# A change to a kernel

A Trainium2 kernel in raw Bass. Each change is traced through the code before it is run; then its result is given, and at the end why.

## The inputs

From the reference program:

~~~python
D_MODEL = 1024
BATCH = 1
SEQ = 512
DEPTH = 2
GRID_W = 64
CTX_LEN = 256
D_MIX = D_MODEL
D_RWKV = D_MIX // 4
RWKV_HEAD_DIM = 64
RWKV_HEADS = D_RWKV // RWKV_HEAD_DIM
DECAY_LORA = 64
ICL_LORA = 64
D_CONV = D_MIX // 4
CONV_WIDTH = 3
D_ATTN = D_MIX // 2
DIFF_HEAD_DIM = 64
DIFF_V_DIM = 2 * DIFF_HEAD_DIM
DIFF_HEADS = D_ATTN // DIFF_V_DIM
Q_BLOCK = 128
ROPE_THETA = 10000.0
ROPE_AXIS_DIM = DIFF_HEAD_DIM // 2
NORM_EPS = 1e-6
RWKV_GN_EPS = 64e-5
IN_SPLITS = (D_RWKV, D_RWKV, D_RWKV, DECAY_LORA, DECAY_LORA, ICL_LORA, ICL_LORA, D_RWKV,
             D_CONV, D_CONV, D_CONV, D_CONV,
             D_ATTN, D_ATTN, D_ATTN, D_ATTN)
D_IN = 4 * D_RWKV + 2 * DECAY_LORA + 2 * ICL_LORA + 4 * D_CONV + 4 * D_ATTN
CHUNK = 64
N_LEFT_CHUNKS = 8
BAND = (N_LEFT_CHUNKS + 1) * CHUNK
HEAD_DIM = 64
N_HEADS_A = 8
N_HEADS_B = 8
A_W = N_HEADS_A * HEAD_DIM
B_W = N_HEADS_B * HEAD_DIM
MIX_W = A_W + B_W
REL_CLIP = 256
LRU_WIDTH = D_MODEL
LRU_BLOCKS = 4
CONV_WIDTH_2 = 4
def setup_inputs(seed=0):
    out = dict(first_inputs(seed))
    for name, value in second_inputs(seed + 1).items():
        if name != "x":
            out[name + "_2"] = value
    return out
def setup_inputs(seed=0):
    import zlib
    import numpy as np
    out = dict(_drawn_inputs(seed))
    spreads = {}
    factors = {'rwkv_w_up': 5.761,
     'rwkv_ln_g': 3.906,
     'rwkv_ln_b': 30.235,
     'diff_subln_g': 2.734,
     'rg_b_a_2': 58.555,
     'rg_b_i_2': 27.394}
    for name, (base, spread) in spreads.items():
        noise = np.random.default_rng([zlib.crc32(name.encode()), seed]).standard_normal(out[name].shape)
        drawn = base * np.exp(spread * noise) if base else spread * noise
        out[name] = __import__('jax').numpy.asarray(drawn.astype(out[name].dtype))
    for name, factor in factors.items():
        out[name] = (out[name] * factor).astype(out[name].dtype)
    return out
~~~

## The kernel

This version passes the check below. Parts that the changes do not touch are left out, as marked.

~~~python
import itertools
import math
from contextlib import ExitStack
import numpy as np
import concourse.bass as bass
from concourse import mybir
ALU = mybir.AluOpType
ACT = mybir.ActivationFunctionType
AXX = mybir.AxisListType.X
F32 = mybir.dt.float32
F32R = mybir.dt.float32r
P = 128
# ... lines 13 to 15 left out
TOK = SEQ + CTX
# ... lines 17 to 32 left out
    at, out = start, {}
# ... lines 34 to 39 left out
def constant_columns():
    cols, parts = {}, []
    def put(name, a):
        cols[name] = (sum(p.shape[1] for p in parts), a.shape[1])
# ... lines 44 to 53 left out
        before = t[:, None] < s[None, :] if d == 0 else t[:, None] > s[None, :]
# ... lines 55 to 73 left out
    return cols, np.concatenate(parts, 1)
CONST_AT, _CONST = constant_columns()
NCONST = _CONST.shape[1]
def build_program(nc, t, out):
    with ExitStack() as ctx:
# ... lines 79 to 105 left out
        def arena(name, shape, dt=F32, off=0):
            size = int(np.prod(shape[1:])) * 4
            assert off + size <= arena_size, (name, off + size, arena_size)
            return place(name, shape, dt, at=at_a + off)
# ... lines 110 to 113 left out
        K1 = 1024
# ... lines 115 to 120 left out
        PW = [ctx.enter_context(nc.psum_tensor(f"PW{i}", [P, 1024], F32)) for i in range(4)]
# ... lines 122 to 129 left out
        class Signal:
            def __init__(self, name, total):
                self.sem, self.base = S(name), totals.get(name, 0)
                totals[name] = self.base + total
            def at(self, n):
                return self.base + n
# ... lines 136 to 170 left out
        def sp_stage(sp, st):
            def do(i, last):
                for u, (v, k0, kb, c0, cstep, o, first, fin) in enumerate(st["body"]):
                    g = i * st["U"] + (st["g0"] + u)
                    wait_pos(sp, S("w_split"), g - 1)
                    sp.dma_start(wraw[:, u % 2, 0:kb, :], v[:, k0:k0 + kb, bass.ds(i * cstep + c0, P)]) \
                        .then_inc(S(f"w_landed{u % 2}"), 16)
            run_turns(sp, st, do)
        def hi_part(act, i, st, u, desc):
# ... lines 180 to 184 left out
            act.activation(whi[:, slot, 0:kb, :], wraw[:, slot, 0:kb, :], ACT.Copy).then_inc(S("w_hi"), 1)
        def lo_part(dve, i, st, u, desc):
# ... lines 187 to 190 left out
            dve.tensor_tensor(wlo[:, slot, 0:kb, :], wraw[:, slot, 0:kb, :], whi[:, slot, 0:kb, :].bitcast(F32),
                              ALU.subtract).then_inc(S("w_split"), 1)
        def in_spare(st, i, u):
            return "spare" in st and isinstance(i, int) and i == 1 and u == 0
        def split_and_evac(eng, which, part, st):
            def do(i, last):
                if "tail" in st and last:
                    st["tail"][which](eng, st)
                    return
                for u, desc in enumerate(st["body"]):
# ... lines 201 to 205 left out
                    if "beside" in st and which in st["beside"]:
                        st["beside"][which](eng, i * st["U"] + u)
                    o = desc[5]
                    if desc[7] and st["outs"][o][0] == which:
# ... lines 210 to 216 left out
                    if desc[7] and which == "dve" and "after" in st:
                        st["after"](eng, i, o)
                    if desc[7] and which == "act" and "after_act" in st:
                        st["after_act"](eng, i, o)
            run_turns(eng, st, do)
            if which == "dve" and "after_dve" in st:
                st["after_dve"](eng)
        def pe_ramp(pe, st, ramp, accs, rhs, n):
# ... lines 225 to 231 left out
            for k in range(8):
                pe.wait_ge(ramp.rounded.sem, ramp.rounded.at(k + 1))
# ... lines 234 to 243 left out
        def pe_stage(pe, st):
            def do(i, last):
# ... lines 246 to 248 left out
                if "ramp" in st and isinstance(i, int) and i == 0:
                    for _ in pe_ramp(pe, st, st["ramp"], [PW[o][:, 0:st["ntok"]] for o in range(2)], st["rhs"], st["ntok"]):
                        pass
                    return
                for u, (v, k0, kb, c0, cstep, o, first, fin) in enumerate(st["body"]):
# ... lines 254 to 281 left out
        class Dense:
            def __init__(self, name, units, rhs, ready=None, split_next=True, first=None, spare=None):
# ... lines 284 to 293 left out
                self.full = Signal("seg_full", sum(not s[4] for s in self.segs))
                self.free = [Signal(f"seg_free{b}", (n + 1 - b) // 2) for b in range(2)]
# ... lines 296 to 312 left out
            def pe_two_parts(self, e):
# ... lines 314 to 331 left out
                for _ in range(self.chunks(0) + self.chunks(1) - 8):
                    yield
            def pe_ramp(self, e):
# ... lines 335 to 348 left out
                for _ in range(self.chunks(0) + self.chunks(1) - 8):
                    yield
            def evacuated(self, u, j=0):
                i = self.where[u, j]
                return self.free[i % 2].sem, self.free[i % 2].at(i // 2 + 1)
# ... lines 354 to 412 left out
        def spin(e, i, count):
            for _ in range(count):
# ... lines 415 to 418 left out
        def to(dest, func=ACT.Copy, ntok=None):
# ... lines 420 to 455 left out
        def sp_rows(sp):
            def rows(i, at, ap, n):
                sp.dma_start(VR[at:at + n, i, :], ap).then_inc(S("vec_rows"), 16)
                n_rows[0] += 16
            for l in range(DEPTH):
                r = LROW
                one = lambda name, a: rows(l, r[name], a.rearrange("(k p) -> k p", p=P), a.shape[0] // P)
# ... lines 463 to 475 left out
            rows(2, b["rg_conv_w"], t["rg_conv_w_2"][0, :, 0].rearrange("j (k p) -> (j k) p", p=P), 32)
            rows(2, b["rg_conv_b"], t["rg_conv_b_2"][0].rearrange("(k p) -> k p", p=P), 8)
            rows(2, b["b_a"], t["rg_b_a_2"][0].rearrange("j (k p) -> (j k) p", p=P), 8)
            rows(2, b["b_i"], t["rg_b_i_2"][0].rearrange("j (k p) -> (j k) p", p=P), 8)
            rows(2, b["lam"], t["rg_lambda_2"][0].rearrange("(k p) -> k p", p=P), 8)
            for n, key in (("mix_pre", "norm_mix_pre_2"), ("mix_post", "norm_mix_post_2"),
                           ("ffn_pre", "norm_ffn_pre_2"), ("ffn_post", "norm_ffn_post_2")):
                rows(2, b[n], t[key].rearrange("l (k p) -> (l k) p", p=P), 16)
# ... lines 484 to 496 left out
        rooted, low_done = Signal("pre_rounded", NB), Signal("pre_low", NB)
# ... lines 498 to 515 left out
        def act_mod_rows(act, i):
# ... lines 517 to 519 left out
            act.activation(mrow[:, i % 2, :], bank(4 + i % 2), ACT.Copy).then_inc(S("mod_rows"), 1)
# ... lines 521 to 577 left out
        def dve_inputs(dve):
# ... lines 579 to 613 left out
            def low(b):
                dve.wait_ge(rooted.sem, rooted.at(b + 1))
                dve.tensor_tensor(hlo[:, b, :], htmp[:, b % 2, :], hhi[:, b, :].bitcast(F32), ALU.subtract) \
# ... lines 617 to 630 left out
        def dve_lambdas(dve):
            dve.wait_ge(S("lam_exps"), 1)
            for l in range(DEPTH):
                init = 0.8 - 0.6 * math.exp(-0.3 * l)
                dve.tensor_tensor(sm[:, 8 + l:9 + l], sm[:, 4 + 2 * l + 1:4 + 2 * l + 2],
                                  sm[:, 4 + 2 * l:4 + 2 * l + 1], ALU.subtract)
                dve.drain()
                dve.tensor_scalar(sm[:, 8 + l:9 + l], sm[:, 8 + l:9 + l], init, None, ALU.subtract)
# ... lines 639 to 664 left out
        def act_inputs(act):
# ... lines 666 to 691 left out
            def rounded(b):
                act.wait_ge(S("h_scaled"), b + 1)
                act.activation(hhi[:, b, :], htmp[:, b % 2, :], ACT.Copy).then_inc(rooted.sem, 1)
            for b in range(2):
                rounded(b)
            for i in range(2, 4):
                act_mod_rows(act, i)
            for b in range(2, NB):
                rounded(b)
# ... lines 701 to 713 left out
        def stream_phase(*sts, before=(), pe=None, dve=None, act=None):
# ... lines 715 to 717 left out
            def engine(which, stage, after):
                def run(e):
                    for part in before:
                        if which in part:
                            part[which](e)
# ... lines 723 to 736 left out
        def squares_beside(name, m, place_at, make_stage):
            ring = place_at(f"msq_{name}", [P, 2, TOK], 0)
            total = place_at(f"msum_{name}", [P, TOK], 6 * K1)
            added, squared = Signal("squares_added", NB - 1), Signal("squares_made", NB)
            def ev(eng, i, o, acc):
# ... lines 742 to 744 left out
                eng.activation(ring[:, o, 0:w], acc, ACT.Square).then_inc(squared.sem, 1)
                d = m[:, bass.ds(i * 2 + o, 1), 0:w].rearrange("p a n -> p (a n)")
                return eng.activation(d, acc, ACT.Copy)
            st = make_stage(ev)
            def add(eng, i, o):
# ... lines 750 to 753 left out
                eng.tensor_tensor(total[:, 0:w], total[:, 0:w], ring[:, o, 0:w], ALU.add)
# ... lines 755 to 761 left out
            def all_but_last(e):
# ... lines 763 to 765 left out
                if "summed" in st:
                    e.wait_ge(squared.sem, squared.at(NB))
                    e.matmul(PW[2][:, 0:SEQ], ones, ring[:, 1, 0:SEQ], start=False, stop=True).then_inc(st["summed"].sem, 1)
            st["after_pe"] = all_but_last
            st["squares"] = ring, total, added
            st["squared"] = squared
            return st, ring[:, 1, :], dict(dve=zero, act=table)
# ... lines 773 to 776 left out
        def post_norm(name, m, last, ntok, gcol):
            segs = SEGS[ntok]
            _, root, rstd, tmp = norm_buffers("post" + name)
            summed, rooted, xnew = (Signal(f"post_{n_}", c) for n_, c in (("summed", 1), ("rooted", 1), ("x", NB)))
# ... lines 781 to 803 left out
        class Edge:
            CUT = ((0, SEQ), (SEQ, TOK))
            def __init__(self, name, m, gpost, gpre, shift):
# ... lines 807 to 809 left out
                self.multiplied, self.ctx_squared, self.ctx_added = (
                    Signal("edge_multiplied", 2), Signal("squares_made", 2), Signal("squares_added", 1))
                self.branch_squared = stages[-1]["squared"]
                self.summed1, self.rooted1, self.xnew = (Signal(f"post_{n_}", c) for n_, c in (
                    ("summed", 2), ("rooted", 2), ("x", 2 * NB)))
                self.made, self.summed, self.rooted, self.scaled, self.rounded, self.low = (
                    Signal(f"pre_{n_}", c) for n_, c in (("squares", 2 * NB), ("summed", 2 * NB), ("rooted", 2),
                                                         ("scaled", 2 * NB), ("rounded", 2 * NB), ("low", 2 * NB)))
            def squares(self, n):
                return self.branch_squared.sem, self.branch_squared.at(NB - 2 + n)
            def pe_tail(self, e, st):
                i, (rhi, rlo) = st["iters"] - 1, st["rhs"]
                ring, total, added = st["squares"]
# ... lines 823 to 851 left out
            def act_tail(self, a, st):
                i = st["iters"] - 1
                ring, total, added = st["squares"]
                def out(u, s):
                    s0, s1 = self.CUT[s]
                    a.activation(ring[:, u, s0:s1], PW[u][:, s0:s1], ACT.Square).then_inc(self.branch_squared.sem, 1)
                    return a.activation(self.m[:, 2 * i + u, s0:s1], PW[u][:, s0:s1], ACT.Copy)
# ... lines 859 to 877 left out
            def dve_tail(self, v, st):
                i = st["iters"] - 1
                ring, total, added = st["squares"]
                def add(s, signal):
                    s0, s1 = self.CUT[s]
                    v.wait_ge(*self.squares(2 * s + 1))
                    v.tensor_tensor(total[:, s0:s1], total[:, s0:s1], ring[:, 0, s0:s1], ALU.add)
# ... lines 885 to 929 left out
            def act_round(self, a, s, b):
                s0, s1 = self.CUT[s]
                a.wait_ge(self.scaled.sem, self.scaled.at(NB * s + b + 1))
                a.activation(hhi[:, b, s0:s1], self.tmp[:, b % 2, s0:s1], ACT.Identity, bias=self.shift(b, s)) \
                 .then_inc(self.rounded.sem, 1)
            def dve_low(self, v, s, b):
                s0, s1 = self.CUT[s]
                v.wait_ge(self.rounded.sem, self.rounded.at(NB * s + b + 1))
                v.scalar_tensor_tensor(out=hlo[:, b, s0:s1], in0=self.tmp[:, b % 2, s0:s1], scalar=self.shift(b, s),
                                       in1=hhi[:, b, s0:s1].bitcast(F32), op0=ALU.add, op1=ALU.subtract).then_inc(self.low.sem, 1)
            def ready(self, k):
                return self.low.sem, self.low.at(k + 1)
            def first(self, k):
                return self.rounded.sem, self.rounded.at(k + 1)
# ... lines 944 to 947 left out
            def act(self, a, st):
# ... lines 949 to 955 left out
                a.activation(self.spare[0], wraw[:, 0], ACT.Copy).then_inc(S("w_hi"), 1)
                self.act_root1(a, 1)
            def dve(self, v, st):
                for _ in self.lat:
# ... lines 960 to 968 left out
                v.tensor_tensor(self.spare[1], wraw[:, 0], self.spare[0].bitcast(F32), ALU.subtract).then_inc(S("w_split"), 1)
        def pre_norm(name, ntok, gcol, shift, xnew=None, into=None):
# ... lines 971 to 974 left out
            made, summed, rooted, scaled, rounded, low_done = (
                Signal(f"pre_{n_}", c) for n_, c in (("squares", NB), ("summed", NB), ("rooted", 1),
                                                     ("scaled", NB), ("rounded", NB), ("low", NB)))
            def act(a):
# ... lines 979 to 988 left out
                for b in range(NB):
# ... lines 990 to 992 left out
                    ins.then_inc(rounded.sem, 1)
# ... lines 994 to 1000 left out
            def dve(v):
                def low(b):
                    v.wait_ge(rounded.sem, rounded.at(b + 1))
                    for s, (s0, s1) in enumerate(segs):
                        ins = v.scalar_tensor_tensor(out=to_lo[:, b, s0:s1], in0=tmp[:, b % 2, s0:s1], scalar=shift(b, s),
                                                     in1=to_hi[:, b, s0:s1].bitcast(F32), op0=ALU.add, op1=ALU.subtract)
# ... lines 1007 to 1019 left out
        class Ramp:
            def __init__(self, name, m, gpost, gpre, into):
# ... lines 1022 to 1027 left out
                (self.summed1, self.rooted1, self.xnew, self.squared, self.summed,
                 self.rounded, self.low, self.rooted) = (Signal(n_, c) for n_, c in (
# ... lines 1030 to 1046 left out
            def act(self, a, st):
                a.wait_ge(self.summed1.sem, self.summed1.at(1))
                inverse_root(a, self.root1, self.work, self.halves(PW[2][:, 0:SEQ]), D, epsc[:, 0:1]).then_inc(self.rooted1.sem, 1)
                for b in range(NB):
                    a.wait_ge(self.xnew.sem, self.xnew.at(b + 1))
                    a.activation(self.into[0][:, b, 0:SEQ], xT[:, b, 0:SEQ], ACT.Identity, scale=self.gpre(b)) \
                     .then_inc(self.rounded.sem, 1)
# ... lines 1054 to 1056 left out
                if "spare" in st:
                    a.wait_ge(S("w_landed0"), (st["g0"] // 2 + 1) * 16 + 16)
                    a.activation(st["spare"][0][:], wraw[:, 0], ACT.Copy).then_inc(S("w_hi"), 1)
                a.wait_ge(self.summed.sem, self.summed.at(NB))
                inverse_root(a, self.rstd, self.work, self.halves(PW[3][:, 0:SEQ]), D, epsc[:, 0:1]).then_inc(self.rooted.sem, 1)
            def dve(self, v, st):
# ... lines 1063 to 1073 left out
                if "spare" in st:
                    v.wait_ge(S("w_hi"), st["g0"] + 3)
                    v.tensor_tensor(st["spare"][1][:], wraw[:, 0], st["spare"][0][:].bitcast(F32), ALU.subtract).then_inc(S("w_split"), 1)
                v.wait_ge(self.rooted.sem, self.rooted.at(1))
            def dve_low(self, v, b):
                v.wait_ge(self.rounded.sem, self.rounded.at(b + 1))
                v.scalar_tensor_tensor(out=self.into[1][:, b, 0:SEQ], in0=xT[:, b, 0:SEQ], scalar=self.gpre(b),
                                       in1=self.into[0][:, b, 0:SEQ].bitcast(F32), op0=ALU.mult, op1=ALU.subtract) \
# ... lines 1082 to 1084 left out
        def split_mix(ntok):
            hr, low_done = Signal("mix_rounded", NB), Signal("mix_low", NB)
            def act(a):
                for b in range(NB):
                    a.activation(hhi[:, b, 0:ntok], mix[:, b, 0:ntok], ACT.Copy).then_inc(hr.sem, 1)
            def dve(v):
                for b in range(NB):
                    v.wait_ge(hr.sem, hr.at(b + 1))
                    v.tensor_tensor(hlo[:, b, 0:ntok], mix[:, b, 0:ntok], hhi[:, b, 0:ntok].bitcast(F32),
                                    ALU.subtract).then_inc(low_done.sem, 1)
            return dict(act=act, dve=dve, ready=lambda k: (low_done.sem, low_done.at(k + 1)))
        def conv_mixer(l, full, before, late=None):
# ... lines 1097 to 1104 left out
            units = [dict(w=kview(t["w_in"][l]), k0=0, kb=8, col=C_CONV + P * j, segs=SEGS[n],
                          evac=put(j, ACT.Silu if j >= 6 else ACT.Copy)) for hp in range(2) for j in (2 + hp, 4 + hp, hp, 6 + hp)]
            dense = Dense(f"conv{l}", units, (hhi, hlo), ready=before[-1]["ready"] if late else edge.ready,
                          **({} if late else dict(first=edge.first, spare=edge.spare)))
            def evacuated(v, i):
                for j in range(len(units[i]["segs"])):
                    v.wait_ge(*dense.evacuated(i, j))
            def dve_conv(v, hp):
                evacuated(v, 4 * hp)
                evacuated(v, 4 * hp + 1)
# ... lines 1115 to 1126 left out
            def dve_gated(v, hp):
                evacuated(v, 4 * hp + 2)
                v.tensor_tensor(y[:, 0:n], y[:, 0:n], cb[:, hp, 0:n], ALU.mult)
                v.drain()
                evacuated(v, 4 * hp + 3)
# ... lines 1132 to 1144 left out
            for i in range(8):
                for c in range(dense.chunks(i)):
# ... lines 1147 to 1153 left out
                    if late and c == 10:
                        order.append(("rows", MFIRST + i))
# ... lines 1156 to 1163 left out
            def pe_program(e):
# ... lines 1165 to 1170 left out
                for name, i in order:
                    if name == "unit":
                        next(units_, None)
                    elif name == "rows":
# ... lines 1175 to 1179 left out
            def act_program(a):
# ... lines 1181 to 1186 left out
                for name, i in order:
                    if name == "unit":
                        next(units_, None)
                    elif name == "rows":
# ... lines 1191 to 1231 left out
        def attention(l, full):
            n = TOK if full else SEQ
            w = kview(t["w_in"][l])
            q, k, vch, vtok = (arena(f"a{n_}{l}", [P, 2, TOK], off=6 * j * K1) for j, n_ in enumerate("qkvt"))
            z = arena(f"az{l}", [P, 4, TOK], off=24 * K1)
            pr = arena(f"apr{l}", [P, 2, 2, TOK], off=36 * K1)
            AT = arena(f"aAT{l}", [P, NT, 512], off=48 * K1)
# ... lines 1239 to 1244 stand in the diff
            HS = 6 if full else 4
            steps = [(h, qt) for h in range(4) for qt in range(HS)]
            ns = len(steps)
            def keys(i):
                return (SEQ, 2) if steps[i][1] >= 4 else (0, NT)
            def put(dest, h):
                return lambda a, s0, s1, acc: a.activation(dest[:, h, s0:s1], acc, ACT.Copy)
            def ringed(dest, h, sig, count):
                def ev(a, s0, s1, acc):
                    if h >= 2 and s0 == 0:
                        a.wait_ge(sig.sem, sig.at(count))
                    return a.activation(dest[:, h % 2, s0:s1], acc, ACT.Copy)
# ... lines 1257 to 1259 left out
            sc_, mx, ex, cb_, tr, at, vt, vk, pv, osq, osum, ort, omix, roped = (
                Signal(f"attn_{nm}", c) for nm, c in (
                    ("scores", 2 * ns), ("max", 2 * ns), ("exps", 2 * ns), ("combined", ns), ("turned", ns2),
                    ("AT", ns2), ("vturn", 8), ("vtok", 8), ("out", nf), ("out_read", nf), ("sums", nf), ("root", nf),
                    ("normed", nf), ("roped", 8)))
            units = []
            for h in range(4):
                for j, (dest, c0, m) in enumerate(((q, C_AQ, n), (k, C_AK, TOK), (vch, C_AV, TOK))):
                    ev = ringed(dest, h, *((sc_, 2 * HS * (h - 1)), (sc_, 2 * HS * (h - 1)), (vt, 2 * (h - 1)))[j])
                    units.append(dict(w=w, k0=0, kb=8, col=c0 + P * h, segs=SEGS[m], evac=ev))
# ... lines 1270 to 1272 left out
            def evacuated(e, u):
                for j in range(len(units[u]["segs"])):
                    e.wait_ge(*dense.evacuated(u, j))
            def final_of(h, is_ctx):
                return 2 * h + is_ctx if full else h
            def turns_before(i):
                return sum(1 if steps[x][1] >= 4 else 2 for x in range(i))
            def pe_scores(e, i):
# ... lines 1281 to 1296 stand in the diff
                nk = keys(i)[1]
                return (range(0, min(4, nk)), range(4, nk))[half]
            def pe_turn(e, i, half):
                kts = part(i, half)
                if not kts:
                    return
                e.wait_ge(cb_.sem, cb_.at(i + 1))
# ... lines 1304 to 1309 left out
            def pe_vturn(e, h, half):
                if half == 0:
                    evacuated(e, 3 * h + 2)
# ... lines 1313 to 1338 left out
            def act_exps(a, i):
# ... lines 1340 to 1342 left out
                for j in range(2):
                    a.wait_ge(mx.sem, mx.at(2 * i + j + 1))
                    a.activation(pr[:, i % 2, j, 0:nk * P], Sc[j][:, 0:nk * P], ACT.Exp, scale=scale,
                                 bias=st[:, 2 + j:3 + j], accum_out=st[:, 4 + j:5 + j]).then_inc(ex.sem, 1)
            def act_at(a, i, half):
                h, qt = steps[i]
# ... lines 1349 to 1352 left out
                if qt in (0, 4) and half == 0 and h:
                    a.wait_ge(pv.sem, pv.at(final_of(h - 1, qt == 4) + 1))
                A, qq = (ATc, qt - 4) if qt >= 4 else (AT, qt)
                m = len(kts)
                a.activation(A[:, kts[0]:kts[0] + m, qq * P:(qq + 1) * P],
                             bank(6)[:, 0:m * P].rearrange("p (a b) -> p a b", b=P), ACT.Copy).then_inc(at.sem, 1)
            def act_vtok(a, h, half):
# ... lines 1360 to 1362 left out
                c0, c1 = ((0, 512), (512, TOK))[half]
                a.activation(vtok[:, h % 2, c0:c1], bank(7)[:, 0:c1 - c0], ACT.Copy).then_inc(vk.sem, 1)
            def act_out(a, h, is_ctx):
# ... lines 1366 to 1370 left out
                a.activation(osb[:, 0, 0:w], bank(7)[:, 0:w], ACT.Copy)
# ... lines 1372 to 1377 left out
            def dve_max(v, i):
                w = keys(i)[1] * P
                for j in range(2):
                    v.wait_ge(sc_.sem, sc_.at(2 * i + j + 1))
                    v.reduce_max(st[:, j:j + 1], Sc[j][:, 0:w], AXX)
# ... lines 1383 to 1402 left out
            def dve_rope(v, h, which):
                x = (q, k)[which][:, h % 2, 0:SEQ]
                v.wait_ge(*dense.evacuated(3 * h + which))
                v.stream_shuffle(rot[:, 0, :], x, [j ^ 16 for j in range(32)])
                v.tensor_tensor(rot[:, 1, :], x, cc("cos"), ALU.mult)
                v.drain()
                v.tensor_tensor(rot[:, 0, :], rot[:, 0, :], cc("sin"), ALU.mult)
# ... lines 1410 to 1415 stand in the diff
                    return {5: [("values", h, 0)], 0: [("sums", h - 1, 0)], 1: [("values", h - 1, 1)],
                            2: [("sums", h - 1, 1)], 3: [("vturn", h, 0)], 4: [("vturn", h, 1)]}[x]
                return {1: [("values", h - 1, 0)], 2: [("sums", h - 1, 0)], 3: [("vturn", h, 0), ("vturn", h, 1)],
                        0: []}[x]
            def real(job):
                return 0 <= job[1] < 4
            per_slot = [0] * (ns + 4)
            at_chunk = {}
            done = sum(dense.chunks(u) for u in range(3))
            lead = done
            for h in range(4):
                nxt = range(3 * (h + 1), 3 * (h + 2)) if h < 3 else range(12, 16)
                total = sum(dense.chunks(u) for u in nxt)
                for x in range(HS):
                    per_slot[HS * h + x] = total * (x + 1) // HS - total * x // HS
            c = 0
# ... lines 1432 to 1437 stand in the diff
                nonlocal c
                for _ in range(m):
                    order.append(("unit", c, 0))
                    if c in at_chunk:
                        order.append(at_chunk[c])
                    c += 1
            chunks(lead - 3)
# ... lines 1445 to 1468 left out
                    elif name == "sums":
                        pe_sums(e, i, x)
                    elif name == "vturn":
                        pe_vturn(e, i, x)
            def act_program(a):
                a.preload_act_table_set("natural_log_exp_and_others")
                units_ = dense.act(a)
# ... lines 1476 to 1481 stand in the diff
                        if i < ns:
                            act_exps(a, i)
                    elif name == "second":
                        if 1 <= i <= ns:
                            act_at(a, i - 1, 1)
                    elif name == "values":
                        act_out(a, i, x)
                    elif name == "sums":
                        act_root(a, i, x)
                    elif name == "vturn":
                        act_vtok(a, i, x)
            def dve_program(v):
                units_ = dense.dve(v)
                for name, i, x in order:
                    if name == "unit":
# ... lines 1497 to 1502 stand in the diff
                        if i < ns:
                            dve_combine(v, i)
                    elif name == "sums":
                        dve_normed(v, i, x)
            phase("attention", sp=dense.sp, pe=pe_program, act=act_program, dve=dve_program)
            silu, gated = Signal("attn_silu", 4), Signal("attn_gated", 1)
            def act_gate(a):
                for h in range(4):
                    evacuated(a, 12 + h)
# ... lines 1512 to 1518 left out
        def rwkv(l, full, gates):
# ... lines 1520 to 1557 left out
            lnorm, s_wup, s_vtok, s_vturn = (Signal("kk_squares", 2), Signal("lora_weights", 32), Signal("rwkv_v_tokens", NT),
                                             Signal("rwkv_v_turned", NT))
            s_kksum, s_kkmax, s_bonus, s_bonsum = (Signal("kk_summed", 2), Signal("kk_bounded", 2), Signal("bonus_terms", 1),
                                                   Signal("bonus_summed", 2))
            s_kkroot = Signal("kk_root", 1)
            up, sigmoids = Signal("lora_up", 4), Signal("lora_sigmoids", 8)
            scl_ka = sm[:, 40:44]
            w_in_k = kview(w_in)
            def put(dest, o, func=ACT.Copy):
# ... lines 1567 to 1571 left out
            stream_units = [dict(w=w_in_k, k0=0, kb=8, col=c0 + P * o, segs=SEGS[m], evac=put(dest, o, func if o == 0 or dest is z else ACT.Copy))
                     for dest, c0, m, func in ((lora, C_LORA, TOK, ACT.Tanh), (k, C_K, TOK, ACT.Copy), (v_, C_V, TOK, ACT.Copy),
                                               (r, C_R, n, ACT.Copy), (z, C_Z, n, ACT.Silu)) for o in range(2)]
            dense = Dense(f"rwkv{l}", stream_units, (hhi, hlo), split_next=False)
            def evacuated(e, u):
                for j in range(len(stream_units[u]["segs"])):
                    e.wait_ge(*dense.evacuated(u, j))
            def pe_up(e, kind, hp):
                if kind == 0 and hp == 0:
                    e.wait_ge(s_wup.sem, s_wup.at(32))
                if hp == 0:
                    evacuated(e, kind)
# ... lines 1584 to 1599 left out
            def dve_scan_decays(v, hp):
                for d in range(2):
                    v.wait_ge(sigmoids.sem, sigmoids.at(2 * hp + d + 1))
                    way = slice(None, None, -1 if d else 1)
                    sums = cum[:, d, hp].rearrange("p c b -> p (c b)")[:, way]
                    v.tensor_tensor_scan(sums, cc("reset"), sums, 0.0, ALU.mult, ALU.add)
            def dve_squares(v):
                for hp in range(2):
                    evacuated(v, 2 + hp)
# ... lines 1609 to 1634 left out
            def pe_vturn(e, T):
                if T == 0:
                    evacuated(e, 4)
                    evacuated(e, 5)
# ... lines 1639 to 1658 left out
            def dve_bonus(v):
                v.tensor_tensor(bon[:, :, 0:n], keys[0][:, :, 0:n], keys[1][:, :, 0:n], ALU.add)
                v.drain()
                for hp in range(2):
                    evacuated(v, 6 + hp)
# ... lines 1664 to 1729 left out
            def count(name, n):
                return Signal(f"rw_{name}", n * NBATCH)
# ... lines 1732 to 1739 left out
            QT_out = Signal("rw_QT_out", NBATCH - first_y)
            owned, chain, y_added = (count(n_, m_) for n_, m_ in (("owned", 1), ("chain", 2), ("y_added", 1)))
            state = Signal("rw_state", 2 * NBATCH - 1)
            def wait(e, sig, per, j, n):
                e.wait_ge(sig.sem, sig.at(per * j + n))
            def tiles(j):
                return [slice(order[d][j] * P, order[d][j] * P + P) for d in range(2)]
# ... lines 1747 to 1766 left out
            def half(i):
                return slice(64 * i, 64 * i + 64)
# ... lines 1769 to 1800 left out
            def pe_scores(e, j, i):
# ... lines 1802 to 1809 left out
                else:
                    evacuated(e, 9)
# ... lines 1812 to 1950 left out
            def act_U(a, j, lv):
# ... lines 1952 to 1957 left out
                a.activation(UT[:].rearrange("p (d r) b -> p d r b", d=2), both_banks(2), ACT.Copy).then_inc(U_out.sem, 1)
            def act_turned(a, j, i):
                out = (ab_out, kw_out)[i]
                wait(a, (turned_ab, turned_kw)[i], 1, j, 1)
                for b, dst in ((0, AW[j % 2][:, :, i, :]), (1, (MB[j % 2][:, :, 2, :], MK[j % 2][:, :, 0, :])[i])):
                    a.activation(dst, bank(b).rearrange("p (g b) -> p g b", b=CH), ACT.Copy).then_inc(out.sem, 1)
# ... lines 1964 to 1970 left out
            def act_G(a, j):
# ... lines 1972 to 1974 left out
                a.activation(G[:].rearrange("p (g i) b -> p i g b", i=2), gq_part(0), ACT.Copy).then_inc(G_out.sem, 1)
# ... lines 1976 to 2068 left out
            def slot(s):
                c, b, a, f = s - 2, s - 1, s + 1, s + 2
                begun = ("decays", "r_decays", "keys", "ends", "Lb")
                instead = [("w0", 0, 0), ("split", 2, 0), ("split", 3, 0), ("split", 4, 0)] if s == LAST else []
# ... lines 2073 to 2103 left out
            def act_scan(a):
                arena2_free(a)
                a.preload_act_table_set("natural_log_exp_and_others")
                for name, j, lv in program:
# ... lines 2108 to 2125 left out
                    elif name == "split":
# ... lines 2127 to 2129 left out
            def dve_scan(v):
# ... lines 2131 to 2133 left out
                for name, j, lv in program:
# ... lines 2135 to 2160 left out
                    elif name == "split" and j < 4:
# ... lines 2162 to 2180 left out
            NG = len(groups)
            sum_bank = [4, 5, 6] if full else [4, 6]
            ro, rd, ra, centred, gate_made = (Signal(n_, c) for n_, c in (
                ("readout_sums", 2 * NG), ("readout_terms", NG), ("readout_root", NG), ("kk_squares", NG), ("kk_root", 1)))
            rounded, low_done, y_done = Signal("mix_rounded", 6 + NG), Signal("mix_low", 4 + NG), Signal("readout_y", NG)
            low_by_pool = Signal("mix_low_pool", 2)
# ... lines 2187 to 2196 left out
            def pool_gate(g):
                for o in (8, 9):
                    evacuated(g, o)
# ... lines 2200 to 2207 left out
            def pool_low(g, b):
                g.wait_ge(rounded.sem, rounded.at(b - 1))
                g.tensor_tensor(hlo[:, b, 0:n], mix[:, b, 0:n], hhi[:, b, 0:n].bitcast(F32), ALU.subtract) \
# ... lines 2211 to 2253 left out
            def act_high(a, b):
                if b == 7:
                    wait(a, QT_out, 1, LAST - first_y, 1)
                a.activation(hhi[:, b, 0:n], mix[:, b, 0:n], ACT.Copy).then_inc(rounded.sem, 1)
            def act_high_y(a, g):
                a.wait_ge(y_done.sem, y_done.at(g + 1))
                a.activation(of(hhi[:, 0:2, :], g), of(y, g), ACT.Copy).then_inc(rounded.sem, 1)
# ... lines 2261 to 2280 left out
            def dve_low(v, b):
                v.wait_ge(rounded.sem, rounded.at(b - 1))
                v.tensor_tensor(hlo[:, b, 0:n], mix[:, b, 0:n], hhi[:, b, 0:n].bitcast(F32), ALU.subtract).then_inc(low_done.sem, 1)
            def dve_low_y(v, g):
                v.wait_ge(rounded.sem, rounded.at(7 + g))
                v.tensor_tensor(of(hlo[:, 0:2, :], g), of(y, g), of(hhi[:, 0:2, :].bitcast(F32), g), ALU.subtract) \
# ... lines 2287 to 2342 left out
        before = []
# ... lines 2344 to 2368 left out
        def attn2(m, last, gpost):
# ... lines 2370 to 2385 left out
            Sc = [PW[1][:, :].rearrange("p (h n) -> p h n", h=2), PW[2][:, :].rearrange("p (h n) -> p h n", h=2)]
# ... lines 2387 to 2408 left out
            def evacuated(o):
                return S(f"evac_done{o % 2}"), o0 // 2 + o // 2 + 1
            def pe_units(e):
                for half, _ in enumerate(pe_ramp(e, st, ramp, (bank(0), bank(1)), h2, SEQ)):
# ... lines 2413 to 2415 left out
                for u, (v, k0, kb, c0, cstep, o, first, fin) in enumerate(body):
# ... lines 2417 to 2454 left out
            def rows(h):
                return slice(64 * h, 64 * h + 64)
            def pe_score(e, i):
                tr, qt, N = i // 4, i % 4, width(i)
                if qt == 0:
                    e.wait_ge(*evacuated(3 * tr))
                    e.wait_ge(*evacuated(3 * tr + 1))
                if i >= 2:
                    e.wait_ge(sg["clear"], i - 1)
                for h in range(2):
                    ins = e.matmul(Sc[i % 2][:, h, 0:N], q[rows(h), tr % 2, qt * P:(qt + 1) * P],
                                   k[rows(h), tr % 2, 0:N], start=True, stop=True)
# ... lines 2467 to 2474 left out
            def pe_vturn(e, tr):
                e.wait_ge(*evacuated(3 * tr + 2))
# ... lines 2477 to 2481 left out
            def pe_values(e, tr):
                e.wait_ge(sg["AT"], 8 * tr + 8)
                e.wait_ge(sg["vtok"], min(tr + 2, TR))
                for kt in range(4):
                    for h in range(2):
                        ins = e.matmul(bank(7)[rows(h), kt * P:SEQ], vtok[:, tr % 2, kt * P + 64 * h:kt * P + 64 * h + 64],
# ... lines 2488 to 2502 left out
            def act_logs(a, i, between):
                N = width(i)
# ... lines 2505 to 2508 left out
                a.activation(Li, Sc[i % 2][:, :, 0:N], ACT.Abs, scale=scale)
# ... lines 2510 to 2514 left out
            def act_exps_b(a, i):
                N = width(i)
# ... lines 2517 to 2520 left out
            def act_exps_a(a, i):
                N = width(i)
# ... lines 2523 to 2527 left out
            def act_at(a, i, h):
                qt, N = i % 4, width(i)
                if qt == 0 and h == 0 and i:
                    a.wait_ge(sg["pv"], i // 4)
                a.wait_ge(sg["turn"], 2 * i + h + 1)
                a.activation(AT[:, h, 0:qt + 1, qt * P:(qt + 1) * P], bank(6)[:, 0:N].rearrange("p (a b) -> p a b", b=P),
                             ACT.Copy).then_inc(sg["AT"], 1)
            def act_vtok(a, tr):
# ... lines 2536 to 2538 left out
                a.activation(vtok[:, tr % 2, :], bank(7), ACT.Copy).then_inc(sg["vtok"], 1)
            def act_out(a, tr):
                a.wait_ge(sg["pv"], tr + 1)
                a.activation(mhi[:, block_of(tr), :], bank(7), ACT.Copy).then_inc(sg["mixhi"], 1)
# ... lines 2543 to 2562 left out
            def dve_first(v, i):
                N, p2 = width(i), 2 * (i // 8)
                v.wait_ge(sg["score"], i + 1)
                if kind(i) == "A":
# ... lines 2567 to 2571 left out
                    v.scalar_tensor_tensor(out=Wi, in0=Sc[i % 2][:, :, 0:N], scalar=scale,
# ... lines 2573 to 2579 left out
                else:
# ... lines 2581 to 2583 left out
                    v.tensor_scalar(C[:, :, 0:N], Sc[i % 2][:, :, 0:N], -scale, 0.0, ALU.mult, ALU.min) \
# ... lines 2585 to 2589 left out
            def dve_scan(v, i):
                N = width(i)
# ... lines 2592 to 2595 left out
                for h in range(2):
                    v.tensor_tensor_scan(C[:, h, N - 1::-1], C[:, h, N - 1::-1], Li[:, h, N - 1::-1], 0.0,
                                         ALU.add, ALU.subtract)
                v.drain()
                v.scalar_tensor_tensor(out=C[:, :, 0:N], in0=Sc[i % 2][:, :, 0:N], scalar=scale, in1=C[:, :, 0:N],
                                       op0=ALU.mult, op1=ALU.add).then_inc(sg["soft"], 1)
                v.drain().then_inc(sg["clear"], 1)
            def dve_prob(v, i):
                N = width(i)
# ... lines 2605 to 2614 left out
            def dve_out(v, tr):
                v.wait_ge(sg["mixhi"], tr + 1)
                b = block_of(tr)
                v.tensor_tensor(mlo[:, b, :], bank(7), mhi[:, b, :].bitcast(F32), ALU.subtract).then_inc(sg["out"], 1)
# ... lines 2619 to 2629 left out
            def pe_begin(e, u, tr):
                nxt = stages[stages.index(st) + 1]
                b = block_of(tr)
                if tr == 0:
                    e.wait_ge(S("w_split"), nxt["g0"] + u + 1)
                    e.wait_ge(*evacuated(nu - 2 + u))
# ... lines 2636 to 2690 left out
            def sp_units(sp):
                for u, (v, k0, kb, c0, cstep, o, first, fin) in enumerate(body):
# ... lines 2693 to 2698 left out
                    sp.dma_start(wraw[:, u % 2, 0:kb, :], v[:, k0:k0 + kb, c0:c0 + P]).then_inc(S(f"w_landed{u % 2}"), 16)
# ... lines 2700 to 2759 left out
        def recurrent(m, last, gpost):
# ... lines 2761 to 2783 left out
            def evacuated(o):
                return S(f"evac_done{o % 2}"), o0 // 2 + o // 2 + 1
# ... lines 2786 to 2825 left out
            def dve_conv(v, pair):
                for b in (2 * pair, 2 * pair + 1):
                    v.wait_ge(*evacuated(b))
# ... lines 2829 to 2866 left out
            def dve_logs(v, b):
                v.wait_ge(lns, b + 1)
                v.tensor_tensor(TH[:, b, :], xr[:, b, :], TH[:, b, :], ALU.subtract).then_inc(lnd, 1)
# ... lines 2870 to 2877 left out
            def act_gelu(a, b):
                a.wait_ge(*evacuated(8 + b))
# ... lines 2880 to 2884 left out
            def act_mixhi(a, b):
                a.wait_ge(gp, b + 1)
                a.activation(mhi[:, b, :], TH[:, b, :], ACT.Copy).then_inc(mh, 1)
            def dve_mixlo(v, b):
                v.wait_ge(mh, b + 1)
                v.tensor_tensor(mlo[:, b, :], TH[:, b, :], mhi[:, b, :].bitcast(F32), ALU.subtract).then_inc(ml, 1)
# ... lines 2891 to 2968 left out
        stream_phase(st, before=[attn_part, dict(zero, begun=attn_begun)])
# ... lines 2970 to 2974 left out
        stream_phase(st, before=[rg_part, dict(zero, ready=rg_ready)])
# ... lines 2976 to 2979 left out
        _, lroot, lrstd, _ = norm_buffers("last")
# ... lines 2981 to 2997 left out
        def act_out(a):
            a.wait_ge(o_summed.sem, o_summed.at(1))
            inverse_root(a, lrstd[:, 0:SEQ], lroot[:, 0:SEQ], PW[2][:, 0:SEQ], D, epsc[:, 0:1]).then_inc(o_rooted.sem, 1)
            for T in range(4):
                a.wait_ge(o_turned.sem, o_turned.at(T + 1))
                a.activation(otok[:, T, 0:512], PW[T][:, 0:512], ACT.Copy).then_inc(o_rows.sem, 1)
            for T in (0, 2):
                a.wait_ge(o_turned.sem, o_turned.at(T + 5))
                a.activation(otok[:, T, 512:D], PW[T][:, 512:D], ACT.Copy).then_inc(o_rows.sem, 1)
# ... lines 3007 to 3030 left out
        def _(sp):
# ... lines 3032 to 3035 left out
        def _(pool):
# ... lines 3037 to 3040 left out
        def _(pe):
            run(pe, "pe")
        @block.scalar
        def _(act):
            run(act, "act")
        @block.vector
        def _(dve):
# ... lines 3048 to 3053 left out
def kernel(**inputs):
# ... lines 3055 to 3062 left out
    _, table = constant_columns()
# ... lines 3064 to 3069 left out
~~~

## The check

Each version is built for the chip and then run in the instruction-level simulator with its race detector on. The run must end, and the outputs must be finite and agree with the reference within bounds. A version can fail by a data race, a semaphore race, a deadlock, NaN or inf, wrong values, a read of memory that it has not written, or a refusal by the build. The simulator fills memory that was never written with NaN and refuses most reads of bytes that still belong to an earlier tile. The race detector takes semaphore waits and drains, with what follows from them, as order. Queue order serves between TensorE's matmuls and transposes, except in the row-tile case below; on another engine it does not order a compute instruction's write after an earlier compute instruction's read, whatever the distance. It also counts as data races, when nothing orders them, two engines on one PSUM bank and 32-partition quadrant, reads included; two matmuls from different row tiles of one tiling mode into one bank and quadrant; and two Pool instructions in which different Q7 cores both read or both write the same 16 partitions, the cores being counted from each operand's start partition. A wait on an engine's compute instruction covers its earlier compute instructions. Most reads of SBUF or PSUM bytes last written under another tensor's name are refused, padding included.

## Change 1, to the kernel above

~~~diff
--- before.py
+++ after.py
@@ -1239,6 +1239,10 @@
             ATc = arena(f"aATc{l}", [P, 2, 256], off=60 * K1)
             rot = arena(f"arot{l}", [P, 2, SEQ], off=62 * K1)
             osb = place(f"aosb{l}", [P, 3, 512], at=at_mix)
+            rounded = [[arena(f"ahi{l}_{j}_{ring}", [P, TOK], F32R, off=((24, 27), (66, 69))[ring][j] * K1) for ring in range(2)]
+                       for j in range(2)]
+            rest = [arena(f"alo{l}_{j}", [P, 2, TOK], F32R, off=6 * j * K1) for j in range(2)]
+            qk_rounded, qk_split = Signal("attn_rounded", 8), Signal("attn_split", 8)
             st = sm[:, 16:32]
             scale = 64 ** -0.5
             Sc = [PW[1], PW[2]]
@@ -1281,16 +1285,18 @@
                 h, qt = steps[i]
                 c0, nk = keys(i)
                 if qt == 0:
-                    e.wait_ge(roped.sem, roped.at(2 * h + 2))
-                    evacuated(e, 3 * h)
-                    evacuated(e, 3 * h + 1)
+                    e.wait_ge(qk_split.sem, qk_split.at(2 * h + 2))
                 if i:
                     e.wait_ge(ex.sem, ex.at(2 * i))
                 for s0 in range(0, nk * P, 512):
                     s1 = min(nk * P, s0 + 512)
                     for j in range(2):
-                        ins = e.matmul(Sc[j][:, s0:s1], q[64 * j:64 * j + 64, h % 2, qt * P:(qt + 1) * P],
-                                       k[64 * j:64 * j + 64, h % 2, c0 + s0:c0 + s1], start=True, stop=True)
+                        rows, cols, keys_ = slice(64 * j, 64 * j + 64), slice(qt * P, (qt + 1) * P), slice(c0 + s0, c0 + s1)
+                        qhi, qlo = rounded[0][h % 2][rows, cols], rest[0][rows, h % 2, cols]
+                        khi, klo = rounded[1][h % 2][rows, keys_], rest[1][rows, h % 2, keys_]
+                        e.matmul(Sc[j][:, s0:s1], qhi, khi, start=True, stop=False)
+                        e.matmul(Sc[j][:, s0:s1], qhi, klo, start=False, stop=False)
+                        ins = e.matmul(Sc[j][:, s0:s1], qlo, khi, start=False, stop=True)
                         if s1 == nk * P:
                             ins.then_inc(sc_.sem, 1)
             def part(i, half):
@@ -1410,6 +1416,15 @@
                 v.drain()
                 v.tensor_tensor(x, rot[:, 0, :], rot[:, 1, :], ALU.add)
                 v.drain().then_inc(roped.sem, 1)
+            def act_round_qk(a, h, which):
+                w = (n, TOK)[which]
+                a.wait_ge(roped.sem, roped.at(2 * h + which + 1))
+                a.activation(rounded[which][h % 2][:, 0:w], (q, k)[which][:, h % 2, 0:w], ACT.Copy).then_inc(qk_rounded.sem, 1)
+            def dve_split_qk(v, h, which):
+                w = (n, TOK)[which]
+                v.wait_ge(qk_rounded.sem, qk_rounded.at(2 * h + which + 1))
+                v.tensor_tensor(rest[which][:, h % 2, 0:w], (q, k)[which][:, h % 2, 0:w],
+                                rounded[which][h % 2][:, 0:w].bitcast(F32), ALU.subtract).then_inc(qk_split.sem, 1)
             def after_slot(s):
                 h, x = s // HS, s % HS
                 if full:
@@ -1432,6 +1447,7 @@
             for u in range(12):
                 if u % 3 < 2:
                     at_chunk[c + 9 if u else 9] = ("rope", u // 3, u % 3)
+                    at_chunk[c + 13 if u else 13] = ("split", u // 3, u % 3)
                 c += dense.chunks(u)
             order, c = [], 0
             def chunks(m):
@@ -1476,6 +1492,8 @@
                 for name, i, x in order:
                     if name == "unit":
                         next(units_, None)
+                    elif name == "split":
+                        act_round_qk(a, i, x)
                     elif name == "first":
                         if 1 <= i <= ns:
                             act_at(a, i - 1, 0)
@@ -1497,6 +1515,8 @@
                         next(units_, None)
                     elif name == "rope":
                         dve_rope(v, i, x)
+                    elif name == "split":
+                        dve_split_qk(v, i, x)
                     elif name == "scores":
                         dve_max(v, i)
                     elif name == "first":
~~~

### Trace

1. Hunks in order.
- Hunk 1: four F32R tensors `ahi{l}_{j}_{ring}` `[P, TOK]` at 24K, 27K, 66K and 69K; two `alo{l}_{j}` `[P, 2, TOK]` at 0 and 6K; signals `attn_rounded` and `attn_split`, 8 each.
- Hunk 2: `pe_scores` drops the waits on `roped`, `evacuated(e, 3 * h)` and `evacuated(e, 3 * h + 1)`, waits on `qk_split`, and issues three F32R matmuls per half into PW[1] or PW[2].
- Hunk 3: adds `act_round_qk` and `dve_split_qk`.
- Hunk 4: places "split" entries in `at_chunk` at c + 13.
- Hunks 5 and 6: dispatch on ACT and DVE.

2. Space and overlap. TOK = 768, so one `[P, TOK]` is 3072 B and q, k, vch, vtok fill 0 to 24K. z fills 24K to 36K, pr 36K to 48K, AT 48K to 60K, ATc 60K to 62K, rot 62K to 66K. Ring 1 of `rounded` takes 66K to 72K, past the printed attention tensors. `arena_size` is left out, so the bound cannot be formed. Ring 0 lies on z[:, 0] and z[:, 1]; `rest` lies exactly on q and k.

3. Does z overwrite ring 0 while head 2 still needs it? Units 12 and 13 are assigned by `range(12, 16)` to the slots of h = 3. Their results reach ACT only after PE's matmuls, issued behind head 2's scores, and matmuls complete in program order. Those scores followed `qk_split`, so DVE's reads of the ring are also behind. ACT's writes of z come after all of them, and head 3 uses ring 1. This overlap is ordered.

4. Does the in-place `rest` leave a bad name? The DVE subtraction reads `aq` or `ak` and writes `alo` at the same addresses, element onto element. The next reader of those bytes is PE, under `alo`. Head h + 2 rewrites them under `aq` or `ak` by the evacuation before rope or rounding reads them. `ringed` waits `sc_.at(2 * HS * (h - 1))`: for h = 2 that is 2 * HS, all of head 0; for h = 3, heads 0 and 1. The old bytes are free then, and by the same wait ACT may overwrite `rounded[...][h % 2]`.

5. Matmuls. The j = 0 operands start at partition 0 and write PW[1]; j = 1 starts at 64 and writes PW[2], so the two row tiles keep separate banks. For nk * P = 768 the pieces are 0:512 and 512:768, inside one bank each. Flags run start on the first and stop on the last, with hi*hi, hi*lo, lo*hi. Only the dropped lo*lo is missing. Each j increments `sc_` once per step on its last piece, so the totals stay 2 * ns.

6. Counts. Splits are placed q then k for each head, so `attn_rounded` and `attn_split` reach 1, 2, ..., 8. Head 0 awaits 2, a middle head 2 awaits 6, head 3 awaits 8. Each split stands before its head's first score in `order`, given that a k unit starts after its q unit and the v unit follows. ACT's round waits for an earlier rope, and DVE's split for ACT's round at the same place; no cycle shows.

7. Which columns does the round read? `w = (n, TOK)[which]`, so k is always read over 0:768, and q over 0:768 when full. A unit over TOK has more than one segment, as `for j in range(len(units[u]["segs"]))` provides for. `dve_rope` works on `[:, h % 2, 0:SEQ]` only and waits `dense.evacuated(3 * h + which)`, with j = 0. Hence `roped` vouches for columns 0:512.

8. Who vouches for columns 512:768? The old `pe_scores` called `evacuated(e, 3 * h + 1)`, covering every j. Hunk 2 removes those waits. `act_round_qk` has only `a.wait_ge(roped.sem, ...)`. Rope sits at c + 9, just after a first segment of eight chunks; the second segment is finished later, so its evacuation can follow the one DVE waited for.

9. Is that evacuation at least earlier in ACT's queue? `chunks` of a two-segment unit is left out. If it is 12, the evacuation is issued before the split at c + 13; if it is 16, the round would read columns 512:768 too early. The choice of 13 beside 9 fits 12, but the printed lines do not settle it.

10. Taking 12, the ACT write of k[:, h % 2, 512:768] and the ACT read of it stand in one queue with no wait naming the second segment. Does another wait cover it? The `roped` value can precede the evacuation. PE's reuse of that bank, if free signals alternate, comes two segments later, after c + 13. The `sc_` and `mx` waits do not descend from that evacuation. The Trainium skill's VectorE page says the per-op DRAIN does not make a same-engine read-after-write safe, and reports stale reads between consecutive ops, a ScalarE accumulator output used as the next op's `scale` among them. `act_gate` in this code itself waits `evacuated(a, 12 + h)` before it reads.

11. DVE's subtraction over 512:768 waits `qk_rounded`, which covers earlier ACT instructions, so the cross-engine side is closed. The open pair is ACT's write against ACT's read.

12. Forecast. Layout, names, counts and banks hold. The likeliest failure is the unordered context-column evacuation before the round, seen as a data race. If chunk timing were 16, a stale or unwritten read is possible. The doubt is whether intervening ACT instructions or unseen waits in the dense generator order the pair, in which case the version passes.

Verdict before the run: it fails with a data race (chance of passing: 44 in 100).

### Result

The version failed with a data race.

~~~text
RaceCondition: Single-core race (core 0)
READ(aq0_82) without proper synchronization with prior op WRITE(aq0_82) which is Activation instruction #83, but this READ is only synchronized with Activation instructions through #82.
Prior Instruction I-13948 : ACT Activation wait:S[w_used]>=9 out=[dt.float32@aq0_82_set+512:[[1536, 128], [1, 256]]] in=[dt.float32@PW0_set+512:[[1024, 128], [1, 256]], 0, 1, 0] func=ActivationFunctionType.Copy  update:S[seg_free1]++1
Current Instruction I-13953 : ACT Activation wait:S[attn_roped]>=1 out=[dt.float32r@ahi0_0_0_92_set:[[768, 128], [1, 768]]] in=[dt.float32@aq0_82_set:[[1536, 128], [1, 768]], 0, 1, 0] func=ActivationFunctionType.Copy  update:S[attn_rounded]++1
~~~

## Trying a fix

Steps 8 to 10 found this fault: I-13948 evacuates columns 512:768 of `aq0_82` and raises `seg_free1`, while I-13953 reads 768 columns after only `attn_roped` >= 1. The round needs a wait on every segment of its unit, for q and k alike.

~~~diff
--- before.py
+++ after.py
@@ -1419,4 +1419,5 @@
             def act_round_qk(a, h, which):
                 w = (n, TOK)[which]
+                evacuated(a, 3 * h + which)
                 a.wait_ge(roped.sem, roped.at(2 * h + which + 1))
                 a.activation(rounded[which][h % 2][:, 0:w], (q, k)[which][:, h % 2, 0:w], ACT.Copy).then_inc(qk_rounded.sem, 1)
~~~

`evacuated` waits for each segment's own signal, so both evacuations precede the round, and `qk_rounded` carries that order to the DVE subtraction. No count or space changes. A deadlock would need a split issued before its second evacuation; the message shows the evacuation first for unit 0, and chunk spacing is likely the same elsewhere. The remaining risk is a second fault in the left-out lines, such as the bytes from 66K to 72K. Chance of passing: 85 in 100.

The patched version passed the check.

The pass confirms that the missing wait was the fault in the simulator, and that no second fault stood behind it in the check; the patched version was not run on a chip. The patch cures it and adds only the order that the read needs. It gives up the chance of the round starting before the second segment's evacuation has completed, and no part of the split. The even chunk spacing in the forecast was a guess at left-out lines, marked as likely.

## Why change 1 failed

The deciding rule comes from the check's text: waits and drains count as order, and a shared ACT queue does not order this read after the write. Before the change the reader was PE, and the old `pe_scores` called `evacuated(e, 3 * h)`, which waits for every segment.

On a chip it is unclear. The VectorE page measured stale same-engine reads, including a ScalarE accumulator used as the next `scale`. This is a tensor read that reaches column 512 after 512 others, which was not run.

The trace in hindsight. The forecast was right. Steps 7, 8 and 10 decided it, and they hold. Steps 9 and 10 rested on the left-out `chunks` and on a guess about the free signals. The message settles the first doubt for q of head 0: the second-segment evacuation, #83, is a prior instruction to the round, so the fault is a missing wait and not a read placed too early. It also settles step 12's doubt whether an unseen wait orders the pair: none does. The patched version's pass fits steps 2 to 6, which found overlap, names, banks and counts sound. It also bears out step 11: with ACT's side ordered, DVE's subtraction needed no wait of its own beyond `qk_rounded`.

To carry over. When a change puts a new reader behind a signal in place of a consumer that waited for every segment, compare the columns that the signal's producer waited for with the columns the new reader takes, even where writer and reader share one queue, unless both are TensorE matmuls or transposes.
